# A change to a kernel

A Trainium2 kernel in Tile. Each change is traced through the code before it is run; then its result is given, and at the end why.

## The inputs

From the reference program:

~~~python
D_MODEL = 1024
BATCH = 1
SEQ = 512
DEPTH = 1
RET_HEADS = 4
RET_DK = 128
RET_DV = 256
RET_CHUNK = 128
ROPE_BASE = 10000.0
ATT_PATTERNS = ((128, 1), (512, 4), (2048, 16))
ATT_GROUPS = 3
ATT_HEADS_PER_GROUP = 4
ATT_HEADS = ATT_GROUPS * ATT_HEADS_PER_GROUP
ATT_DH = 128
ATT_QBLOCK = 128
REL_BUCKETS = 32
REL_MAX_EXACT = REL_BUCKETS // 2
REL_MAX_DIST = 2048
N_EXPERTS = 32
TOP_K = 4
D_EXPERT = D_MODEL
SWIGLU_LIMIT = 7.0
SWIGLU_ALPHA = 1.702
MOE_BLOCK = 128
EPS = 1e-6
GN_EPS = 1e-5
RET_QK_W = RET_HEADS * RET_DK
RET_V_W = RET_HEADS * RET_DV
ATT_W = ATT_HEADS * ATT_DH
ATT_OUT_W = ATT_HEADS_PER_GROUP * ATT_DH
IN_SPLITS = (RET_QK_W, RET_QK_W, RET_V_W, RET_V_W, ATT_W, ATT_W, ATT_W, D_MODEL, D_MODEL)
IN_W = 9728
kernel_name = "hybrid_retention_dilated_moe_block"
_drawn_inputs = setup_inputs
def setup_inputs(seed: int = 0) -> dict:
    key = jax.random.key(seed)
    ks = jax.random.split(key, 20)
    D, L, E, F = D_MODEL, DEPTH, N_EXPERTS, D_EXPERT
    nrm = jax.random.normal
    f32 = jnp.float32
    return {
        "x": nrm(ks[0], (BATCH, SEQ, D), f32),
        "c": nrm(ks[1], (BATCH, D), f32),
        "w_ada": nrm(ks[2], (L, D, 6 * D), f32) * (0.5 * D ** -0.5),
        "b_ada": nrm(ks[3], (L, 6 * D), f32) * 0.02,
        "g_mix": 1.0 + 0.02 * nrm(ks[4], (L, D), f32),
        "w_in": nrm(ks[5], (L, D, IN_W), f32) * D ** -0.5,
        "rel_bias": nrm(ks[6], (REL_BUCKETS, ATT_HEADS), f32) * 0.2,
        "w_ret_o": nrm(ks[7], (L, RET_V_W, D), f32) * RET_V_W ** -0.5,
        "w_att_o": nrm(ks[8], (L, ATT_OUT_W, D), f32) * ATT_OUT_W ** -0.5,
        "w_o": nrm(ks[9], (L, D, D), f32) * D ** -0.5,
        "g_ffn": 1.0 + 0.02 * nrm(ks[10], (L, D), f32),
        "w_router": nrm(ks[11], (L, D, E), f32) * D ** -0.5,
        "b_router": nrm(ks[12], (L, E), f32) * 0.01,
        "w_mlp1": nrm(ks[13], (L, E, D, 2 * F), f32) * D ** -0.5,
        "b_mlp1": nrm(ks[14], (L, E, 2 * F), f32) * 0.01,
        "w_mlp2": nrm(ks[15], (L, E, F, D), f32) * F ** -0.5,
        "b_mlp2": nrm(ks[16], (L, E, D), f32) * 0.01,
        "g_final": 1.0 + 0.02 * nrm(ks[17], (D,), f32),
    }
def setup_inputs(seed=0):
    import zlib
    import numpy as np
    out = dict(_drawn_inputs(seed))
    spreads = {}
    factors = {'g_mix': 5.731,
     'rel_bias': 5.897,
     'g_ffn': 3.877,
     'b_router': 6.305,
     'b_mlp1': 8.0,
     'b_mlp2': 64.0,
     'g_final': 8.449}
    for name, (base, spread) in spreads.items():
        noise = np.random.default_rng([zlib.crc32(name.encode()), seed]).standard_normal(out[name].shape)
        drawn = base * np.exp(spread * noise) if base else spread * noise
        out[name] = __import__('jax').numpy.asarray(drawn.astype(out[name].dtype))
    for name, factor in factors.items():
        out[name] = (out[name] * factor).astype(out[name].dtype)
    return out
~~~

## The kernel

This version passes the check below. Parts that the changes do not touch are left out, as marked.

~~~python
import math
from contextlib import ExitStack
import numpy as np
import concourse.bass as bass
import concourse.tile as tile
import concourse.bacc as bacc
from concourse import mybir
from concourse.bass import ds
F32 = mybir.dt.float32
F32R = mybir.dt.float32r
BF = mybir.dt.bfloat16
I32 = mybir.dt.int32
U32 = mybir.dt.uint32
AF = mybir.ActivationFunctionType
OP = mybir.AluOpType
AX = mybir.AxisListType
PSUM = bass.MemoryType.PSUM
P = 128
D = 1024
S = 512
KC = 8
NT = 4
E = 32
CAP = 96
F2 = 2048
EPS = 1e-6
# ... lines 27 to 30 left out
NRA = 5
NRB = 3
NRC = 4
LH = 6
LL = 4
POOL_SET = (3, 11, 19)
ROWS = S + P
# ... lines 38 to 43 left out
def _constants():
# ... lines 45 to 52 left out
    dec = []
# ... lines 54 to 57 left out
    oh = np.zeros((33, 896), np.float32)
    def put(base, t, dist, valid):
        if valid:
            oh[int(_bucket(dist)), base + t] = 1.0
        else:
            oh[32, base + t] = 1.0
    for t in range(384):
        d = 255 - t
        put(0, t, max(d, 0), 0 <= d <= 128)
    for t in range(256):
        m = 127 - t
        put(384, t, 4 * max(m, 0), m >= 0)
# ... lines 70 to 76 stand in the diff
    m[:, 352:384] = np.arange(32)[None, :]
    m[:, 384] = np.arange(P)
# ... lines 79 to 86 stand in the diff
    V, A, G, PE, SP = nc.vector, nc.scalar, nc.gpsimd, nc.tensor, nc.sync
    dbg = dbg or {}
    top = ExitStack()
    cp = top.enter_context(tc.tile_pool(name="const", bufs=1))
    wr = top.enter_context(tc.tile_pool(name="wr", bufs=NRA))
    hlx = ExitStack()
    hl = hlx.enter_context(tc.tile_pool(name="hl", bufs=4))
    def dram(ap, off, dims):
# ... lines 95 to 101 stand in the diff
    mhalf = cp.tile([P, 1], F32, name="mhalf")
    G.memset(mhalf, -0.5)
    xn2 = nc.dram_tensor("s_h2", [ROWS, D], F32).ap()
    acc = nc.dram_tensor("s_acc", [ROWS, D], F32).ap()
    modr = nc.dram_tensor("s_mod", [1, 4096], F32).ap()
    btab = nc.dram_tensor("s_bias", [4, 896], F32).ap()
    stA = [nc.dram_tensor(f"s_sta{h}", [S, 2], F32).ap() for h in range(4)]
    stB = [nc.dram_tensor(f"s_stb{h}", [S, 2], F32).ap() for h in range(4)]
    wada, win = a["w_ada"], a["w_in"]
    def load_cols(src, ncols, col0, n, t, kc=KC, eng=SP):
        eng.dma_start(t, dram(src, col0, [[ncols, P], [P * ncols, kc], [1, n]]))
    def rms_cols(ss, n, eps, pool, eng=V):
        r = pool.tile([P, 2], F32, name="rms", bufs=4)
        eng.tensor_scalar(r[:, 0:1], ss, 1.0 / n, eps, op0=OP.mult, op1=OP.add)
        G.tensor_tensor(r[:, 1:2], r[:, 0:1], mhalf, op=OP.pow)
        return r[:, 1:2]
    p1 = ExitStack()
    psA = p1.enter_context(tc.tile_pool(name="psA", bufs=2, space=PSUM))
    ph = p1.enter_context(tc.tile_pool(name="hT", bufs=1, side="right", reuse_waits="tile"))
# ... lines 121 to 138 left out
    def want(key, src, ncols, col0, kc=KC):
# ... lines 140 to 149 left out
    def split(key, kc=KC, pool=hl, eng=V):
        raw = fetch(key)
        hi = pool.tile([P, KC, P], F32R, name="w_hi", tag="hi")
        lo = pool.tile([P, KC, P], F32R, name="w_lo", tag="lo")
# ... lines 154 to 156 left out
    def unit(key, mh, ml, kc=KC):
        hi, lo = split(key, kc)
        ps = psA.tile([P, S], F32, name="pp", tag="pp")
# ... lines 160 to 164 left out
    def unit_tok(key0, key1, order, v):
        raw = [fetch(key0), fetch(key1)]
        halves = []
        for q in range(2):
            hi = hl.tile([P, 4, 2, P], F32R, name="w_hi", tag="hi")
            lo = hl.tile([P, 4, 2, P], F32R, name="w_lo", tag="lo")
# ... lines 171 to 189 left out
        for kc in range(KC):
# ... lines 191 to 196 left out
        pb_ = psA.tile([P, S], F32, name="pb", tag="pt")
# ... lines 198 to 227 left out
    first.enter_context(tc.manual_schedule(engines={mybir.EngineType.DVE, mybir.EngineType.PE, mybir.EngineType.Activation}))
    qk0 = [(base, g, 0) for base in (AQ, AK) for g in range(3)]
    with ExitStack() as s0:
        p0 = s0.enter_context(tc.tile_pool(name="p0", bufs=1, side="right", reuse_waits="tile"))
        hx = s0.enter_context(tc.tile_pool(name="hx", bufs=2, side="right", reuse_waits="tile"))
# ... lines 233 to 261 left out
        def modulate(p):
# ... lines 263 to 268 left out
            for kc in (2 * p, 2 * p + 1):
                A.activation(hTh[:, kc], xnT[:, kc], AF.Identity, bias=sh[:, kc:kc + 1], scale=gm[:, kc:kc + 1])
                ht.append(p0.tile([P, S], F32, name="ht", bufs=2))
# ... lines 272 to 281 left out
        def products(p, us):
            for u in us:
                hi, lo = w0[u]
# ... lines 285 to 298 left out
        for t in range(NT):
            for q in range(2):
                pt = psA.tile([P, 4, P], F32, name="pt", tag="pt")
# ... lines 302 to 309 left out
        def split0(u, eng=V):
            pool = hl if u < 4 else hx
            hi = pool.tile([P, KC, P], F32R, name="w_hi", tag="hi")
            lo = pool.tile([P, KC, P], F32R, name="w_lo", tag="lo")
# ... lines 314 to 335 left out
        ada_pe(3, 0, None, ac)
        ada_pe(3, 1, None, ad)
        modulate(3)
        products(2, range(5, 6))
        products(3, range(6))
    first.close()
# ... lines 342 to 347 stand in the diff
    bias = p1c.tile([P, 4, 512], F32, name="bias")
    def bias_tiles():
        with ExitStack() as sb:
            pb = sb.enter_context(tc.tile_pool(name="pb", bufs=1, side="right", reuse_waits="tile"))
            rel = pb.tile([33, 12], F32, name="rel")
            G.memset(rel, NEG)
            G.dma_start(rel[0:32], a["rel_bias"])
            bk = pb.tile([33, 896], F32, name="bk")
            G.dma_start(bk, a["k_bucket"])
            bv = pb.tile([4, 896], F32, name="bv")
            for g, (c0, n) in enumerate(((0, 384), (384, 256), (640, 256))):
                pv = psA.tile([P, S], F32, name="pv", tag="pt")
# ... lines 360 to 366 stand in the diff
            G.dma_start(flip, a["k_flip"])
            for h in range(4):
                pv = psA.tile([P, S], F32, name="pv", tag="pt")
                PE.matmul(pv, flip, bf[:, h], start=True, stop=True)
                V.tensor_copy(bias[:, h], pv)
    def p_order(ap):
        return ap.rearrange("p (a t) -> p t a", t=4)
    for h in range(4):
# ... lines 375 to 383 left out
        for g in range(3):
            ps = pu[3 + g] if h == 0 else unit((AK, g, h), hTh, hTl)
            k = p1w.tile([P, S], F32, name=f"k{g}")
            if g:
                V.tensor_copy(k.rearrange("p (t a) -> p t a", t=4), p_order(ps))
            else:
                V.tensor_copy(k, ps)
# ... lines 391 to 397 stand in the diff
                ps = psA.tile([P, 2, 256], F32, name="sc", tag="ps")
            lo = max(n - 1, 0)
            w = (n + 1 - lo) * P
            PE.matmul(ps[:, n % 2, 256 - w:], qT[0][:, n * P:(n + 1) * P], kT[0][:, lo * P:(n + 1) * P],
                      start=True, stop=True)
            V.scalar_tensor_tensor(s[:, n, 256 - w:], ps[:, n % 2, 256 - w:], SCALE, bias[:, h, 256 - w:256],
                                   op0=OP.mult, op1=OP.add)
# ... lines 405 to 411 left out
        st = p1w.tile([P, 8, 2], F32, name="st")
# ... lines 413 to 449 left out
        for b0 in range(0, len(blocks), 4):
            grp = blocks[b0:b0 + 4]
            pt = psA.tile([P, NT, P], F32, name="pt", tag="pt")
# ... lines 453 to 468 left out
        ada_row(h)
    s1.close()
    if "att" in dbg:
        SP.dma_start(dbg["att"].rearrange("(h p) t -> p h t", p=P), atH.bitcast(F32))
        SP.dma_start(dbg["att_l"].rearrange("(h p) t -> p h t", p=P), atL.bitcast(F32))
    rp = p1.enter_context(tc.tile_pool(name="rp", bufs=1, side="right", reuse_waits="tile"))
# ... lines 475 to 487 stand in the diff
    G.dma_start(xn2[S:], z)
    def gates(h, yn):
        for c in range(2):
            ps = unit((RG, h, c), hTh, hTl)
            sg = p2w.tile([P, S], F32, name="sg")
            A.activation(sg, ps, AF.Sigmoid)
            V.tensor_mul(sg, sg, ps)
            pt = psA.tile([P, NT, P], F32, name="pt", tag="pt")
# ... lines 496 to 501 left out
    for h in range(4):
# ... lines 503 to 518 left out
            ps = psA.tile([P, S], F32, name="rs", tag="ps")
# ... lines 520 to 524 left out
        for i in range(NT):
# ... lines 526 to 530 left out
            bs = p2w.tile([P, 6], F32, name="bs")
# ... lines 532 to 536 left out
            V.tensor_scalar(yn[:, i], y, mv[:, 0:1], mv[:, 3:4], op0=OP.subtract, op1=OP.mult)
        gates(h, yn)
        ada_row(4 + h)
    s2.close()
    if "ret" in dbg:
        SP.dma_start(dbg["ret"].rearrange("(h p) t -> p h t", p=P), rtH.bitcast(F32))
    s3 = ExitStack()
    mpx = ExitStack()
    mp = mpx.enter_context(tc.tile_pool(name="mp", bufs=1))
    mw = s3.enter_context(tc.tile_pool(name="mw", bufs=2, side="right", reuse_waits="tile"))
    wrt = mp.tile([P, KC, E], F32, name="wrt")
    brt = mp.tile([P, E], F32, name="brt")
    wrg = mp.tile([P, KC, E], F32, name="wrg")
    G.dma_start(wrt, a["w_router"].rearrange("o (k p) e -> p (o k) e", p=P))
    G.dma_start(brt, bcast(a["b_router"], 0, E))
    mgH = mp.tile([P, KC, S], F32R, name="mgH")
    mgL = mp.tile([P, KC, S], F32R, name="mgL")
    for m in range(KC):
        ps = unit((GB, m), hTh, hTl)
        sb_ = mw.tile([P, S], F32, name="sgb", bufs=1)
        A.activation(sb_, ps, AF.Sigmoid)
        ps = unit((GA, m), hTh, hTl)
        sa_ = mw.tile([P, S], F32, name="sga", bufs=1)
        A.activation(sa_, ps, AF.Sigmoid)
        ps = unit(("wb", m), atH, atL, 4)
        V.tensor_mul(sb_, sb_, ps)
        ps = unit(("wa", m), rtH, rtL)
# ... lines 564 to 576 left out
    wb = mx.enter_context(tc.tile_pool(name="wrB", bufs=NRB, side="right", reuse_waits="tile"))
    rt = mx.enter_context(tc.tile_pool(name="rt", bufs=1, side="right", reuse_waits="tile"))
    rk1 = rt.tile([P, NT, E], F32, name="rk1")
    aux = rt.tile([P, NT, E, 6], BF, name="aux")
    selb = rt.tile([P, NT, E], BF, name="selb")
    trib = rt.tile([P, 2, P], BF, name="trib")
    V.tensor_copy(trib[:, 0], misc[:, 128:256])
    V.memset(trib[:, 1], 1.0)
    V.tensor_copy(aux[:, :, :, 0], misc[:, 384:385].to_broadcast([P, NT * E]).rearrange("p (t e) -> p t e", t=NT))
    for t in range(NT):
# ... lines 587 to 595 stand in the diff
        if kc % 2 == 0:
            w = wr.tile([P, 2, D], F32, name="w_o", tag="wr")
            SP.dma_start(w, dram(a["w_o"], kc * P * D, [[D, P], [P * D, 2], [1, D]]))
        pl = hl if kc < 4 else hl2
        hi = pl.tile([P, D], F32R, name="wo_hi", tag="hi")
        lo = pl.tile([P, D], F32R, name="wo_lo", tag="lo")
        A.activation(hi, w[:, kc % 2], AF.Copy)
        V.tensor_sub(lo, w[:, kc % 2], hi.bitcast(F32))
        wo.append((hi, lo))
    rows3 = q1.tile([P, 3, D], F32, name="rows3")
    for i in range(3):
        G.dma_start(rows3[:, i], bcast(modr, i * D, D))
    gtA, shF, gF = (rows3[:, i] for i in range(3))
    mcol = cp.tile([P, 2, KC], F32, name="mcol")
    G.dma_start(mcol, dram(modr, D, [[1, P], [D, 2], [P, KC]]))
    iota32 = misc[:, 352:384]
    def router_consts():
        V.tensor_tensor(wrg, wrt, mcol[:, 1, :, None].to_broadcast([P, KC, E]), op=OP.mult)
        pl = psB.tile([P, E], F32, name="pl", tag="ms")
        for kc in range(KC):
            PE.matmul(pl, mcol[:, 0, kc:kc + 1].to_broadcast([P, P]), wrt[:, kc], start=(kc == 0), stop=(kc == KC - 1))
        V.tensor_add(brt, pl, brt)
    def gemm(ts):
        o = {(t, n): psB.tile([P, 512], F32, name="o", tag="o", bufs=4) for t in ts for n in range(2)}
        for kc in range(KC):
            for t in ts:
                rows_t = slice(t * P, (t + 1) * P)
                for n in range(2):
                    hi, lo = (g[:, n * 512:(n + 1) * 512] for g in wo[kc])
                    PE.matmul(o[t, n], mgH[:, kc, rows_t], hi, start=(kc == 0), stop=False)
# ... lines 626 to 654 stand in the diff
            SP.dma_start(dbg["lg"][rows_t], lg)
        m8 = q2.tile([P, 8], F32, name="m8")
        V.max(m8, lg)
        i8 = q2.tile([P, 8], U32, name="i8")
        V.max_index(i8, m8, lg)
        i4 = q2.tile([P, 4], F32, name="i4")
        V.tensor_copy(i4, i8[:, :4])
        oh = q2.tile([P, 4, E], F32, name="oh4", bufs=1)
        V.tensor_tensor(oh, iota32[:, None, :].to_broadcast([P, 4, E]), i4[:, :, None].to_broadcast([P, 4, E]),
                        op=OP.is_equal)
        sel = q2.tile([P, E], F32, name="sel", bufs=1)
        V.tensor_reduce(sel, oh.rearrange("p k e -> p e k"), axis=AX.X, op=OP.add)
        V.tensor_copy(selb[:, t], sel)
# ... lines 668 to 676 stand in the diff
        V.tensor_tensor(oh, oh, e4[:, :, None].to_broadcast([P, 4, E]), op=OP.mult)
        gt = q2.tile([P, 2, E], F32, name="gt", bufs=1)
        V.tensor_reduce(gt[:, 1], oh.rearrange("p k e -> p e k"), axis=AX.X, op=OP.add)
        V.tensor_scalar(gt[:, 0], gt[:, 1], nm[:, 0:1], None, op0=OP.mult)
        V.tensor_copy(aux[:, t, :, 3], gt[:, 0])
# ... lines 682 to 731 stand in the diff
        return hi
    def low(src, hi, pool):
# ... lines 734 to 740 stand in the diff
                        op=OP.is_equal)
        return oh
    def slot_sum(oh, aux_e):
        ps = psC.tile([CAP, 8], F32, name="psl", tag="sl", bufs=1)
# ... lines 745 to 751 stand in the diff
        G.tensor_add(sl[:, 7:8], sl[:, 0:1], sl[:, 1:2])
# ... lines 753 to 761 stand in the diff
        return idx, gate, xg
    def slots(rk_e, aux_e):
        return slot_rows(slot_sum(slot_hot(rk_e), aux_e))
    def turn_pe(xg, q):
        pt = psC.tile([P, 4, CAP], F32, name="pt", tag="pt", bufs=3)
        for i in range(4):
            c = 4 * q + i
            PE.transpose(pt[:, i], xg[:, c * P:(c + 1) * P], ident[:CAP, :CAP])
        return pt
# ... lines 771 to 780 stand in the diff
        ln = m2.tile([CAP, 256], F32, name="ln", bufs=1)
        V.tensor_scalar(ln, u[:, 1::2], 8.0, -6.0, op0=OP.min, op1=OP.max)
        sg = m2.tile([CAP, 256], F32, name="sg")
        A.activation(sg, gl, AF.Sigmoid, scale=1.702)
        return gl, ln, sg
    def swiglu_b(gl, ln, sg):
# ... lines 787 to 790 left out
    def finish(y, gate, idx):
        ys = m2.tile([CAP, D], F32, name="ys", tag="xy", bufs=1)
        for n in range(2):
            c = slice(n * 512, (n + 1) * 512)
            V.scalar_tensor_tensor(ys[:, c], y[n], gate, gtF[:CAP, c], op0=OP.mult, op1=OP.mult)
        G.indirect_dma_start(out=acc, out_offset=bass.IndirectOffsetOnAxis(ap=idx[:, :1], axis=0), in_=ys,
                             in_offset=None, compute_op=OP.add)
    def overflow_list():
        pc = psC.tile([E, E], F32, name="pc", tag="pt", bufs=3)
        for t in range(NT):
            PE.matmul(pc, trib[:, 1, :E], selb[:, t], start=(t == 0), stop=(t == NT - 1))
        cn = m1.tile([E, 4, E], F32, name="cn")
        V.tensor_scalar(cn[:, 0], pc, float(CAP), None, op0=OP.is_gt)
        for b in range(2, 6):
            V.scalar_tensor_tensor(cn[:, 0], pc, float(b * CAP), cn[:, 0], op0=OP.is_gt, op1=OP.add)
        V.memset(cn[:, 2], 1.0)
        V.tensor_tensor_scan(cn[:, 1], cn[:, 2], cn[:, 0], 0.0, op0=OP.mult, op1=OP.add)
        V.tensor_scalar(cn[:, 2], cn[:, 1], misc[:E, 384:385], None, op0=OP.is_le)
        V.tensor_mul(cn[:, 3], cn[:, 2], cn[:, 1])
        le = m1.tile([E, 8], F32, name="le")
        V.tensor_reduce(le[:, 0:1], cn[:, 2], axis=AX.X, op=OP.add)
        V.tensor_reduce(le[:, 3:4], cn[:, 3], axis=AX.X, op=OP.max)
        V.tensor_sub(le[:, 4:5], misc[:E, 384:385], le[:, 3:4])
        V.tensor_scalar(le[:, 1:2], le[:, 4:5], 1.0, float(CAP), op0=OP.add, op1=OP.mult)
# ... lines 815 to 876 stand in the diff
            if kind == "A":
# ... lines 878 to 885 stand in the diff
                xh, xl = X[e]
# ... lines 887 to 907 stand in the diff
                y = state["y", e]
                B_ = state[st]
# ... lines 910 to 916 stand in the diff
            prep_hi(i + LH)
            prep_lo(i + LL)
            if kind == "A":
                if q == 2 and st:
                    B_ = state[st - 1]
                    B_["ah"] = m2.tile([P, 2, CAP], F32R, name="ah")
# ... lines 923 to 930 stand in the diff
                    turn_copy(state["xp", q - 1], q - 1, *X[e + 1])
                if st == 0 and q == 3:
                    state[0]["av"] = swiglu_b(*swiglu_a(state[0]["u"]))
            else:
                if st + 1 < nstep:
                    N_ = state[st + 1]
# ... lines 937 to 940 left out
                if j == 3 and q == 1:
                    finish(y, SL[e][1], SL[e][0])
                if st == nstep - 2 and q == 1:
                    B_ = state[st + 1]
                    B_["pt"] = psC.tile([P, 2, CAP], F32, name="pt", tag="pt", bufs=3)
                    for k in range(2):
                        PE.transpose(B_["pt"][:, k], B_["av"][:, k * P:(k + 1) * P], ident[:CAP, :CAP])
                    B_["ah"] = m2.tile([P, 2, CAP], F32R, name="ah")
# ... lines 949 to 954 stand in the diff
    with tc.For_i(0, extra) as it:
        ev = nc.values_load(li[0:1, ds(it, 1), 0:1], min_val=0, max_val=E - 1)
        bo = m1.tile([P, 1], F32, name="bo")
        V.tensor_copy(bo, lb[:, ds(it, 1), 1:2])
        rke = m1.tile([P, NT], F32, name="rke")
# ... lines 960 to 966 stand in the diff
        bb2 = wc.tile([1, D], F32, name="bb2", tag="wc")
        SP.dma_start(bb2, a["b_mlp2"][0, ds(ev, 1)])
        xT = wc.tile([P, KC, CAP], F32, name="xT", tag="wc")
        for q in range(2):
            pt = psC.tile([P, 4, CAP], F32, name="pt", tag="pt", bufs=3)
            for i in range(4):
# ... lines 973 to 976 left out
        for j in range(4):
# ... lines 978 to 986 left out
            pt = psC.tile([P, 2, CAP], F32, name="pt", tag="pt", bufs=3)
# ... lines 988 to 990 left out
            V.tensor_copy(aT, pt)
            w = wb.tile([P, 2, D], F32, name="w_x2", tag="wb")
            SP.dma_start(w, w2[0, ds(ev, 1)].rearrange("o (k p) n -> p (o k) n", p=P)[:, 2 * j:2 * j + 2])
            for k in range(2):
                for n in range(2):
                    c = slice(n * 512, (n + 1) * 512)
# ... lines 997 to 1003 stand in the diff
        ss = m2.tile([P, 1], F32, name="ss")
        A.activation(at[:, 1], at[:, 0], AF.Square, accum_out=ss)
        r = rms_cols(ss, D, EPS, m2)
        V.scalar_tensor_tensor(at[:, 0], at[:, 0], r, gfin, op0=OP.mult, op1=OP.mult)
        SP.dma_start(out[0, t * P:(t + 1) * P], at[:, 0])
    s5.close()
# ... lines 1010 to 1027 left out
~~~

## The check

Each version is built for the chip and then run in the instruction-level simulator with its race detector on. The run must end, and the outputs must be finite and agree with the reference within bounds. A version can fail by a data race, a semaphore race, a deadlock, NaN or inf, wrong values, a read of memory that it has not written, or a refusal by the build. The simulator fills memory that was never written with NaN and refuses most reads of bytes that still belong to an earlier tile. Tile gives a tile its slot at its first write; tiles of one tag take their slots in the order in which the code first writes them, while other ready work may be reordered; a deadlock over slots is found when the kernel is built.

## Change 1, to the kernel above

~~~diff
--- before.py
+++ after.py
@@ -70,7 +70,7 @@
         put(640, t, 4 * max(m, 0), m >= 0 and m % 4 == 0)
     c["k_bucket"] = oh
     c["k_flip"] = np.ascontiguousarray(np.eye(P, dtype=np.float32)[::-1])
-    m = np.zeros((P, 420), np.float32)
+    m = np.zeros((P, 394), np.float32)
     m[:, 0:128] = np.eye(P)
     m[:, 128:256] = (np.arange(P)[:, None] < np.arange(P)[None, :])
     m[:, 256:352] = np.arange(1, 97)[None, :]
@@ -79,8 +79,12 @@
     m[:, 385] = S + np.arange(P)
     m[:, 386] = -(S + np.arange(P))
     m[:, 387] = np.arange(P) % 32
-    m[:64, 388:420] = np.tile(np.eye(32), (2, 1))
+    for r in range(6):
+        m[[r, 32 + r], 388 + r] = 1.0
+    m[6, 388:392] = 1.0
     c["k_misc"] = m
+    c["k_odd"] = np.zeros((32, 512), np.float32)
+    c["k_odd"][6, 1::2] = 1.0
     return c
 def body(tc, a, out, dbg=None, stop=None):
     nc = tc.nc
@@ -95,7 +99,7 @@
         return bass.AP(tensor=ap.tensor, offset=ap.offset + off, ap=dims)
     def bcast(ap, off, n, parts=P):
         return dram(ap, off, [[0, parts], [1, n]])
-    misc = cp.tile([P, 420], F32, name="misc")
+    misc = cp.tile([P, 394], F32, name="misc")
     ident = misc[:, 0:128]
     ones_r = cp.tile([P, P], F32, name="ones_r")
     G.memset(ones_r, 1.0)
@@ -342,6 +346,11 @@
     attp = p1.enter_context(tc.tile_pool(name="attp", bufs=1, side="right", reuse_waits="tile"))
     atH = attp.tile([P, 4, S], F32R, name="atH")
     atL = attp.tile([P, 4, S], F32R, name="atL")
+    p2c = p1.enter_context(tc.tile_pool(name="p2c", bufs=1, side="right", reuse_waits="tile"))
+    rope = p2c.tile([P, 2, S], F32, name="rope")
+    G.dma_start(rope, a["k_rope"])
+    dec = p2c.tile([P, 4, S], F32, name="dec")
+    G.dma_start(dec, a["k_decay"])
     s1 = ExitStack()
     p1c = s1.enter_context(tc.tile_pool(name="p1c", bufs=1, side="right", reuse_waits="tile"))
     p1w = s1.enter_context(tc.tile_pool(name="p1w", bufs=2, side="right", reuse_waits="tile"))
@@ -360,7 +369,7 @@
                 PE.matmul(pv[:4, :n], rel[:, 4 * g:4 * g + 4], bk[:, c0:c0 + n], start=True, stop=True)
                 V.tensor_copy(bv[:, c0:c0 + n], pv[:4, :n])
             G.dma_start(btab, bv)
-            bf = pb.tile([P, 4, 512], F32, name="bf")
+            bf = p1w.tile([P, 4, 512], F32, name="bf", tag="s", bufs=1)
             for c0, n, o in ((0, 256, 0), (384, 128, 256), (640, 128, 384)):
                 G.dma_start(bf[:, :, o:o + n], dram(btab, c0, [[1, P], [896, 4], [1, n]]))
             flip = pb.tile([P, P], F32, name="flip")
@@ -391,7 +400,7 @@
             kT.append(k)
         if h == 0:
             bias_tiles()
-        s = p1w.tile([P, 8, 256], F32, name="s", bufs=1)
+        s = p1w.tile([P, 8, 256], F32, name="s", tag="s", bufs=1)
         G.memset(s[:, 0, 0:P], NEG)
         for n in range(NT):
             if n % 2 == 0:
@@ -475,13 +484,8 @@
     rtH = rp.tile([P, KC, S], F32R, name="rtH")
     rtL = rp.tile([P, KC, S], F32R, name="rtL")
     s2 = ExitStack()
-    p2c = s2.enter_context(tc.tile_pool(name="p2c", bufs=1, side="right", reuse_waits="tile"))
     p2w = s2.enter_context(tc.tile_pool(name="p2w", bufs=2, side="right", reuse_waits="tile"))
     SP.dma_start(misc[:, 128:], a["k_misc"][:, 128:])
-    rope = p2c.tile([P, 2, S], F32, name="rope")
-    G.dma_start(rope, a["k_rope"])
-    dec = p2c.tile([P, 4, S], F32, name="dec")
-    G.dma_start(dec, a["k_decay"])
     z = wr.tile([P, D], F32, name="z", tag="wr")
     G.memset(z, 0.0)
     G.dma_start(acc[S:], z)
@@ -587,9 +591,10 @@
         G.memset(aux[:, t, :, 1], float(P * t))
     G.memset(aux[:, :, :, 2], 1.0)
     s4 = ExitStack()
-    psB = s4.enter_context(tc.tile_pool(name="psB", bufs=2, space=PSUM, reuse_waits="tile"))
+    psx = ExitStack()
+    psB = psx.enter_context(tc.tile_pool(name="psB", bufs=2, space=PSUM, reuse_waits="tile"))
+    q2 = s4.enter_context(tc.tile_pool(name="q2", bufs=2, side="right", reuse_waits="tile"))
     q1 = s4.enter_context(tc.tile_pool(name="q1", bufs=1, side="right", reuse_waits="tile"))
-    q2 = s4.enter_context(tc.tile_pool(name="q2", bufs=2, side="right", reuse_waits="tile"))
     hl2 = mpx.enter_context(tc.tile_pool(name="hl2", bufs=4, reuse_waits="tile"))
     wo = []
     for kc in range(KC):
@@ -626,29 +631,55 @@
                     PE.matmul(o[t, n], mgL[:, kc, rows_t], hi, start=False, stop=False)
                     PE.matmul(o[t, n], mgH[:, kc, rows_t], lo, start=False, stop=(kc == KC - 1))
         return o
-    def residual(t, oo):
+    w1, w2 = a["w_mlp1"], a["w_mlp2"]
+    nstep = 4 * E
+    order = []
+    for st in range(nstep + 1):
+        if st < nstep:
+            order += [("A", st, q) for q in range(4)]
+        if st:
+            order += [("B", st - 1, k) for k in range(2)]
+    tiles = [order[i] for i in range(0, len(order), 2)]
+    loaded, his, los = {}, {}, {}
+    def load(i, pool, tag):
+        kind, st, q = tiles[i]
+        e, j = divmod(st, 4)
+        w = pool.tile([P, 2048], F32, name="w_moe", tag=tag)
+        if kind == "A":
+            src = dram(w1, e * D * F2 + q * 2 * P * F2 + j * 512, [[F2, P], [P * F2, 4], [1, 512]])
+            SP.dma_start(w.rearrange("p (k n) -> p k n", k=4), src)
+        else:
+            src = dram(w2, e * D * D + j * 2 * P * D, [[D, P], [P * D, 2], [1, D]])
+            SP.dma_start(w.rearrange("p (k n) -> p k n", k=2), src)
+        loaded[i] = w
+    ring = [(wr, "wr")] * NRA + [(wb, "wb")] * NRB
+    x1s, rs, ohr = {}, {}, {}
+    def load_x(t, n):
+        xt = q2.tile([P, 512], F32, name="xt")
+        SP.dma_start(xt, a["x"][0, t * P:(t + 1) * P, n * 512:(n + 1) * 512])
+        return xt
+    def residual(t, n, o, xt, ss):
+        if n == 0:
+            x1s[t] = q2.tile([P, D], F32, name="x1", bufs=3)
+        c = slice(n * 512, (n + 1) * 512)
+        V.tensor_mul(x1s[t][:, c], o, gtA[:, c])
+        V.tensor_add(x1s[t][:, c], x1s[t][:, c], xt)
+    def turn(t, n):
+        pt = psB.tile([P, NT, P], F32, name="pt", tag="pt")
+        for i in range(4):
+            PE.transpose(pt[:, i], x1s[t][:, n * 512 + i * P:n * 512 + (i + 1) * P], ident)
+        x1T = q2.tile([P, 4, P], F32, name="x1T", bufs=1)
+        A.activation(x1T, pt, AF.Copy)
+        return x1T
+    def square(t, n, o, ss):
+        A.activation(o, x1s[t][:, n * 512:(n + 1) * 512], AF.Square, accum_out=ss[:, n:n + 1])
+    def logits(n, x1T, pl):
+        for k in range(4):
+            PE.matmul(pl, x1T[:, k], wrg[:, 4 * n + k], start=(n == 0 and k == 0), stop=(n == 1 and k == 3))
+    def route(t, ss, pl):
         rows_t = slice(t * P, (t + 1) * P)
-        xt = q2.tile([P, D], F32, name="xt")
-        SP.dma_start(xt, a["x"][0, rows_t])
-        x1 = q2.tile([P, D], F32, name="x1")
-        x1T = q2.tile([P, KC, P], F32, name="x1T", bufs=1)
-        ss = q2.tile([P, 4], F32, name="ss")
-        for n in range(2):
-            c = slice(n * 512, (n + 1) * 512)
-            o = oo[t, n]
-            V.tensor_mul(x1[:, c], o, gtA[:, c])
-            V.tensor_add(x1[:, c], x1[:, c], xt[:, c])
-            pt = psB.tile([P, NT, P], F32, name="pt", tag="pt")
-            for i in range(4):
-                PE.transpose(pt[:, i], x1[:, n * 512 + i * P:n * 512 + (i + 1) * P], ident)
-            A.activation(x1T[:, 4 * n:4 * n + 4], pt, AF.Copy)
-            A.activation(xt[:, c], x1[:, c], AF.Square, accum_out=ss[:, n:n + 1])
-            for kc in range(4 * n, 4 * n + 4):
-                if kc == 0:
-                    pl = psB.tile([P, E], F32, name="pl", tag="ms")
-                PE.matmul(pl, x1T[:, kc], wrg[:, kc], start=(kc == 0), stop=(kc == KC - 1))
         V.tensor_add(ss[:, 2:3], ss[:, 0:1], ss[:, 1:2])
-        r = rms_cols(ss[:, 2:3], D, EPS, q2)
+        r = rs[t] = rms_cols(ss[:, 2:3], D, EPS, q2)
         lg = q2.tile([P, E], F32, name="lg", bufs=1)
         V.scalar_tensor_tensor(lg, pl, r, brt, op0=OP.mult, op1=OP.add)
         if "lg" in dbg:
@@ -668,9 +699,13 @@
         pr = psB.tile([P, E], F32, name="pr", tag="ms")
         for tt in range(t + 1):
             PE.matmul(pr, trib[:, 0 if tt == t else 1], selb[:, tt], start=(tt == 0), stop=(tt == t))
-        V.scalar_tensor_tensor(rk1[:, t], pr, 1.0, sel, op0=OP.add, op1=OP.mult)
         nm = q2.tile([P, 2], F32, name="nm")
         V.tensor_scalar(nm[:, 0:1], m8[:, 0:1], -1.0, None, op0=OP.mult)
+        V.scalar_tensor_tensor(rk1[:, t], pr, 1.0, sel, op0=OP.add, op1=OP.mult)
+        ohr[t] = q2.tile([P, CAP], F32, name="ohr")
+        V.tensor_scalar(ohr[t], iota96, rk1[:, t, 0:1], r, op0=OP.is_equal, op1=OP.mult)
+        return m8, nm, oh
+    def gate(t, m8, nm, oh):
         e4 = q2.tile([P, 4], F32, name="e4")
         A.activation(e4, m8[:, :4], AF.Exp, bias=nm[:, 0:1], accum_out=nm[:, 1:2])
         V.reciprocal(nm[:, 0:1], nm[:, 1:2])
@@ -682,50 +717,74 @@
         V.tensor_sub(gt[:, 1], gt[:, 0], aux[:, t, :, 3])
         V.tensor_copy(aux[:, t, :, 4], gt[:, 1])
         V.tensor_sub(aux[:, t, :, 5], gt[:, 1], aux[:, t, :, 4])
-        SP.dma_start(acc[rows_t], x1)
-        V.scalar_tensor_tensor(xt, x1, r, gF, op0=OP.mult, op1=OP.mult)
-        V.tensor_add(xt, xt, shF)
-        SP.dma_start(xn2[rows_t], xt)
+    def h_rows(t, n, last=False):
+        c = slice(n * 512, (n + 1) * 512)
+        hb = q2.tile([P, 512], F32, name="hb")
+        if last:
+            A.activation(hb, x1s[t][:, c], AF.Copy, scale=rs[t])
+            G.tensor_tensor(hb, hb, gF[:, c], op=OP.mult)
+        else:
+            V.scalar_tensor_tensor(hb, x1s[t][:, c], rs[t], gF[:, c], op0=OP.mult, op1=OP.mult)
+        G.tensor_tensor(hb, hb, shF[:, c], op=OP.add)
+        return hb
+    def h_store(t, n, hb):
+        SP.dma_start(xn2[t * P:(t + 1) * P, n * 512:(n + 1) * 512], hb)
+    def x1_store(t):
+        SP.dma_start(acc[t * P:(t + 1) * P], x1s[t])
+    def gather0(t, xp, kcs=range(KC)):
+        for kc in kcs:
+            PE.matmul(xp[kc // 4][:, kc % 4], x1s[t][:, kc * P:(kc + 1) * P], ohr[t], start=(t == 0 and kc % 4 == 0),
+                      stop=(t == NT - 1), skip_group_check=True)
+    def token_tile(t, o):
+        ss = q2.tile([P, 4], F32, name="ss")
+        pl = psB.tile([P, E], F32, name="pl", tag="ms")
+        for n in range(2):
+            residual(t, n, o[t, n], load_x(t, n), ss)
+            x1T = turn(t, n)
+            square(t, n, o[t, n], ss)
+            logits(n, x1T, pl)
+        m8, nm, oh = route(t, ss, pl)
+        x1_store(t)
+        for n in range(2):
+            h_store(t, n, h_rows(t, n))
+        gate(t, m8, nm, oh)
+    iota96 = misc[:, 256:352]
     o01 = gemm((0, 1))
     router_consts()
-    residual(0, o01)
+    token_tile(0, o01)
     o2 = gemm((2,))
-    residual(1, o01)
-    o3 = gemm((3,))
-    residual(2, o2)
-    residual(3, o3)
-    s4.close()
+    token_tile(1, o01)
+    for i in range(len(ring)):
+        load(i, *ring[i])
+    main = ExitStack()
+    xt3 = [load_x(3, n) for n in range(2)]
+    token_tile(2, o2)
+    main.enter_context(tc.manual_schedule())
+    ss3 = q2.tile([P, 4], F32, name="ss")
+    pl3 = psB.tile([P, E], F32, name="pl", tag="ms")
+    o3 = [psB.tile([P, 512], F32, name="o", tag="o", bufs=4) for _ in range(2)]
+    xp0 = [psB.tile([P, 4, CAP], F32, name="xp", tag="o", bufs=4) for _ in range(2)]
+    def gemm3(n, kcs):
+        rows_t = slice(3 * P, 4 * P)
+        for kc in kcs:
+            hi, lo = (g[:, n * 512:(n + 1) * 512] for g in wo[kc])
+            PE.matmul(o3[n], mgH[:, kc, rows_t], hi, start=(kc == 0), stop=False)
+            PE.matmul(o3[n], mgL[:, kc, rows_t], hi, start=False, stop=False)
+            PE.matmul(o3[n], mgH[:, kc, rows_t], lo, start=False, stop=(kc == KC - 1))
+    gemm3(0, range(5))
+    gather0(0, xp0)
+    gemm3(0, range(5, KC))
+    residual(3, 0, o3[0], xt3[0], ss3)
+    gemm3(1, range(5))
+    x1T = turn(3, 0)
+    square(3, 0, o3[0], ss3)
+    gemm3(1, range(5, KC))
+    logits(0, x1T, pl3)
     mpx.close()
     hlx.close()
     s5 = ExitStack()
-    psC = s5.enter_context(tc.tile_pool(name="psC", bufs=2, space=PSUM, reuse_waits="tile"))
+    hm = s5.enter_context(tc.tile_pool(name="hm", bufs=1, reuse_waits="tile"))
     wc = s5.enter_context(tc.tile_pool(name="wrC", bufs=NRC, reuse_waits="tile"))
-    hm = s5.enter_context(tc.tile_pool(name="hm", bufs=1, reuse_waits="tile"))
-    m1 = s5.enter_context(tc.tile_pool(name="m1", bufs=1, side="right", reuse_waits="tile"))
-    m2 = s5.enter_context(tc.tile_pool(name="m2", bufs=2, side="right", reuse_waits="tile"))
-    gtF = m1.tile([P, D], F32, name="gtF")
-    G.dma_start(gtF, bcast(modr, 3 * D, D))
-    sel64 = m1.tile([64, E], F32R, name="sel64")
-    V.tensor_copy(sel64, misc[:64, 388:420])
-    bs = []
-    for nm_, n in (("b_mlp1", F2), ("b_mlp2", D)):
-        raw = wr.tile([64, n], F32, name="b_raw", tag="wr")
-        for hh in range(2):
-            G.dma_start(raw[32 * hh:32 * hh + 32], a[nm_][0])
-        if n == F2:
-            V.tensor_scalar(raw[:, 1::2], raw[:, 1::2], 1.0, None, op0=OP.add)
-        b_ = m1.tile([64, n], F32R, name="b_hl" + nm_)
-        V.tensor_copy(b_, raw)
-        V.tensor_sub(b_[32:64], raw[32:64], b_[32:64].bitcast(F32))
-        bs.append(b_)
-    b1s, b2s = bs
-    w1, w2 = a["w_mlp1"], a["w_mlp2"]
-    ring = [0]
-    pools = [(wr, "wr")] * NRA + [(wb, "wb")] * NRB + [(wc, "wc")] * NRC
-    def raw_tile():
-        pl, tag = pools[ring[0] % len(pools)]
-        ring[0] += 1
-        return pl.tile([P, 2048], F32, name="w_moe", tag=tag)
     def high(src):
         hi = hm.tile([P, 1024], F32R, name="w_hi", bufs=LH + 2)
         A.activation(hi, src, AF.Copy)
@@ -734,7 +793,79 @@
         lo = hm.tile([P, 1024], F32R, name="w_lo", bufs=LL + 2)
         (G if pool else V).tensor_tensor(lo, src, hi.bitcast(F32), op=OP.subtract)
         return lo
-    iota96 = misc[:, 256:352]
+    def part(i):
+        return loaded[i // 2][:, (i % 2) * 1024:(i % 2) * 1024 + 1024]
+    def prep_hi(i):
+        if i < len(order):
+            his[i] = high(part(i))
+            if i % 24 in POOL_SET:
+                los[i] = low(part(i), his[i], True)
+    def prep_lo(i):
+        if i >= len(order):
+            return
+        if i % 24 not in POOL_SET:
+            los[i] = low(part(i), his[i], False)
+        if i % 2:
+            del loaded[i // 2]
+            k = i // 2 + len(ring)
+            if k < len(tiles):
+                load(k, *ring[k % len(ring)])
+    residual(3, 1, o3[1], xt3[1], ss3)
+    gather0(1, xp0, range(0, 6))
+    x1T = turn(3, 1)
+    gather0(1, xp0, range(6, KC))
+    square(3, 1, o3[1], ss3)
+    x1_store(3)
+    for k in range(NRC):
+        load(len(ring) + k, wc, "wc")
+    ring += [(wc, "wc")] * NRC
+    low_first = hm.tile([P, 1024], F32R, name="w_lo", bufs=LL + 2)
+    prep_hi(0)
+    gather0(2, xp0, range(0, 4))
+    logits(1, x1T, pl3)
+    gather0(2, xp0, range(4, KC))
+    V.tensor_tensor(low_first, part(0), his[0].bitcast(F32), op=OP.subtract)
+    los[0] = low_first
+    r3 = route(3, ss3, pl3)
+    hb3 = [h_rows(3, n, True) for n in range(2)]
+    prep_hi(1)
+    gather0(3, xp0)
+    gate(3, *r3)
+    prep_lo(1)
+    for n in range(2):
+        h_store(3, n, hb3[n])
+    s4.close()
+    m2 = s5.enter_context(tc.tile_pool(name="m2", bufs=2, side="right", reuse_waits="tile"))
+    m1 = s5.enter_context(tc.tile_pool(name="m1", bufs=1, side="right", reuse_waits="tile"))
+    def x_tiles():
+        xh = m2.tile([P, KC, CAP], F32R, name="xh")
+        xl = m2.tile([P, KC, CAP], F32R, name="xl")
+        return xh, xl
+    X = {0: x_tiles()}
+    xm = m2.tile([P, KC, CAP], F32, name="xm", tag="xy", bufs=1)
+    for kp in range(0, KC, 2):
+        for kc in (kp, kp + 1):
+            src, gc, sc_ = xp0[kc // 4][:, kc % 4], mcol[:, 1, kc:kc + 1], mcol[:, 0, kc:kc + 1]
+            A.activation(X[0][0][:, kc], src, AF.Identity, bias=sc_, scale=gc)
+            V.tensor_scalar(xm[:, kc], src, gc, sc_, op0=OP.mult, op1=OP.add)
+        V.tensor_sub(X[0][1][:, kp:kp + 2], xm[:, kp:kp + 2], X[0][0][:, kp:kp + 2].bitcast(F32))
+    psx.close()
+    psC = s5.enter_context(tc.tile_pool(name="psC", bufs=2, space=PSUM, reuse_waits="tile"))
+    sel6 = m1.tile([64, 6], F32R, name="sel6")
+    G.tensor_copy(sel6, misc[:64, 388:394])
+    braw = m1.tile([32, 512], F32, name="braw")
+    SP.dma_start(braw, a["k_odd"])
+    bhls = {}
+    def bias_load(e):
+        SP.dma_start(braw[0:4], dram(a["b_mlp1"], e * F2, [[512, 4], [1, 512]]))
+        SP.dma_start(braw[4:6], dram(a["b_mlp2"], e * D, [[512, 2], [1, 512]]))
+    def bias_split(e):
+        b = bhls[e] = m1.tile([64, 512], F32R, name="bhl", bufs=2)
+        A.activation(b[0:32], braw, AF.Copy)
+        V.tensor_sub(b[32:64], braw, b[0:32].bitcast(F32))
+    def bias_mm(ps, e, r, start, stop):
+        PE.matmul(ps, sel6[:, r:r + 1].to_broadcast([64, CAP]), bhls[e], start=start, stop=stop)
+    gtF = m1.tile([P, D], F32, name="gtF")
     def slot_hot(rk_e):
         oh = m2.tile([P, NT, CAP], BF, name="oh", bufs=1)
         V.tensor_tensor(oh, iota96[:, None, :].to_broadcast([P, NT, CAP]), rk_e[:, :, None].to_broadcast([P, NT, CAP]),
@@ -745,7 +876,7 @@
         for t in range(NT):
             PE.matmul(ps[:, :6], oh[:, t], aux_e[:, t], start=(t == 0), stop=(t == NT - 1))
         return ps
-    def slot_rows(ps):
+    def slot_rows(ps, fetch_rows=True):
         sl = m2.tile([CAP, 10], F32, name="sl")
         A.activation(sl[:, :6], ps[:, :6], AF.Copy)
         G.tensor_scalar(sl[:, 6:7], sl[:, 2:3], misc[:CAP, 386:387], misc[:CAP, 385:386], op0=OP.mult, op1=OP.add)
@@ -753,9 +884,11 @@
         idx = m2.tile([CAP, 1], I32, name="idx", bufs=4)
         G.tensor_add(sl[:, 9:10], sl[:, 6:7], sl[:, 7:8])
         G.tensor_copy(idx, sl[:, 9:10])
-        xg = m2.tile([CAP, D], F32, name="xg", tag="xy", bufs=1)
-        G.indirect_dma_start(out=xg, out_offset=None, in_=xn2,
-                             in_offset=bass.IndirectOffsetOnAxis(ap=idx[:, :1], axis=0))
+        xg = None
+        if fetch_rows:
+            xg = m2.tile([CAP, D], F32, name="xg", tag="xy", bufs=1)
+            G.indirect_dma_start(out=xg, out_offset=None, in_=xn2,
+                                 in_offset=bass.IndirectOffsetOnAxis(ap=idx[:, :1], axis=0))
         G.tensor_add(sl[:, 8:9], sl[:, 3:4], sl[:, 4:5])
         gate = m2.tile([CAP, 1], F32, name="gate", bufs=4)
         G.tensor_add(gate, sl[:, 8:9], sl[:, 5:6])
@@ -771,10 +904,6 @@
     def turn_copy(pt, q, xh, xl):
         A.activation(xh[:, 4 * q:4 * q + 4], pt, AF.Copy)
         V.tensor_sub(xl[:, 4 * q:4 * q + 4], pt, xh[:, 4 * q:4 * q + 4].bitcast(F32))
-    def x_tiles():
-        xh = m2.tile([P, KC, CAP], F32R, name="xh")
-        xl = m2.tile([P, KC, CAP], F32R, name="xl")
-        return xh, xl
     def swiglu_a(u):
         gl = m2.tile([CAP, 256], F32, name="gl", bufs=1)
         V.tensor_scalar(gl, u[:, ::2], 7.0, None, op0=OP.min)
@@ -815,62 +944,17 @@
         V.tensor_copy(le[:, 2:3], cn[:, 1, E - 1:E])
         ld = nc.dram_tensor("s_list", [E, 3], F32).ap()
         G.dma_start(ld, le[:, 0:3])
-        lb = m1.tile([P, E, 3], F32, name="lb")
-        G.dma_start(lb.rearrange("p a b -> p (a b)"), bcast(ld, 0, 3 * E))
-        li = m1.tile([1, E, 3], I32, name="li")
-        V.tensor_copy(li, lb[0:1])
-        return lb, li
-    nstep = 4 * E
-    order = []
-    for st in range(nstep + 1):
-        if st < nstep:
-            order += [("A", st, q) for q in range(4)]
-        if st:
-            order += [("B", st - 1, k) for k in range(2)]
-    tiles = []
-    for i in range(0, len(order), 2):
-        tiles.append(order[i])
-    loaded, his, los = {}, {}, {}
-    def load(i):
-        kind, st, q = tiles[i]
-        e, j = divmod(st, 4)
-        w = raw_tile()
-        if kind == "A":
-            src = dram(w1, e * D * F2 + q * 2 * P * F2 + j * 512, [[F2, P], [P * F2, 4], [1, 512]])
-            SP.dma_start(w.rearrange("p (k n) -> p k n", k=4), src)
-        else:
-            src = dram(w2, e * D * D + j * 2 * P * D, [[D, P], [P * D, 2], [1, D]])
-            SP.dma_start(w.rearrange("p (k n) -> p k n", k=2), src)
-        loaded[i] = w
-    def part(i):
-        return loaded[i // 2][:, (i % 2) * 1024:(i % 2) * 1024 + 1024]
-    def prep_hi(i):
-        if i < len(order):
-            his[i] = high(part(i))
-            if i % 24 in POOL_SET:
-                los[i] = low(part(i), his[i], True)
-    def prep_lo(i):
-        if i >= len(order):
-            return
-        if i % 24 not in POOL_SET:
-            los[i] = low(part(i), his[i], False)
-        if i % 2:
-            del loaded[i // 2]
-            if i // 2 + len(pools) < len(tiles):
-                load(i // 2 + len(pools))
-    for i in range(len(pools)):
-        load(i)
-    state = {}
-    X = {}
-    SL = {0: slots(rk1[:, :, 0], aux[:, :, 0])}
-    X[0] = x_tiles()
-    for q in range(2):
-        turn_copy(turn_pe(SL[0][2], q), q, *X[0])
-    with tc.manual_schedule():
-        for i in range(LH):
+        return ld
+    lb = m1.tile([P, E, 3], F32, name="lb")
+    li = m1.tile([1, E, 3], I32, name="li")
+    state, SL = {}, {}
+    bias_load(0)
+    for i in range(1, LH):
+        if i > 1:
             prep_hi(i)
-            if i < LL:
-                prep_lo(i)
+        if 1 < i < LL:
+            prep_lo(i)
+    if True:
         for i, (kind, st, q) in enumerate(order):
             e, j = divmod(st, 4)
             hi, lo = his.pop(i), los.pop(i)
@@ -878,8 +962,6 @@
                 if q == 0:
                     S_ = state[st] = {}
                     S_["u"] = psC.tile([CAP, 512], F32, name="u", tag="u")
-                    PE.matmul(S_["u"], sel64[:, e:e + 1].to_broadcast([64, CAP]), b1s[:, j * 512:(j + 1) * 512],
-                              start=True, stop=False)
                     if j == 0:
                         state["y", e] = [psC.tile([CAP, 512], F32, name="y", tag="y") for _ in range(2)]
                 u = state[st]["u"]
@@ -887,21 +969,29 @@
                 for k in range(2):
                     kc = 2 * q + k
                     c = slice(k * 512, (k + 1) * 512)
-                    PE.matmul(u, xh[:, kc], hi[:, c], start=False, stop=False)
+                    PE.matmul(u, xh[:, kc], hi[:, c], start=(kc == 0), stop=False)
                     PE.matmul(u, xh[:, kc], lo[:, c], start=False, stop=False)
-                    PE.matmul(u, xl[:, kc], hi[:, c], start=False, stop=(kc == KC - 1))
+                    PE.matmul(u, xl[:, kc], hi[:, c], start=False, stop=False)
+                if q == 3:
+                    bias_mm(u, e, j, False, True)
                 if q == 1 and st:
                     B_ = state[st - 1]
                     B_["pt"] = psC.tile([P, 2, CAP], F32, name="pt", tag="pt", bufs=3)
                     for k in range(2):
                         PE.transpose(B_["pt"][:, k], B_["av"][:, k * P:(k + 1) * P], ident[:CAP, :CAP])
-                if st == 6 and q == 0:
-                    lb, li = overflow_list()
-                if j == 1 and e + 1 < E:
+                if q == 0:
+                    if st == 6:
+                        ld = overflow_list()
+                    if st == 9:
+                        G.dma_start(lb.rearrange("p a b -> p (a b)"), bcast(ld, 0, 3 * E))
+                    if st == 14:
+                        V.tensor_copy(li, lb[0:1])
+                nx = 0 if st == 0 else e + 1
+                if j == 1 and nx < E or st == 0:
                     if q == 0:
-                        state["oh"] = slot_hot(rk1[:, :, e + 1])
+                        state["oh"] = slot_hot(rk1[:, :, nx])
                     if q == 2:
-                        state["ps"] = slot_sum(state["oh"], aux[:, :, e + 1])
+                        state["ps"] = slot_sum(state["oh"], aux[:, :, nx])
                 if j == 3 and e + 1 < E and q < 2:
                     state["xp", q] = turn_pe(SL[e + 1][2], q)
             else:
@@ -910,7 +1000,7 @@
                 for n in range(2):
                     c = slice(n * 512, (n + 1) * 512)
                     if j == 0 and q == 0:
-                        PE.matmul(y[n], sel64[:, e:e + 1].to_broadcast([64, CAP]), b2s[:, c], start=True, stop=False)
+                        bias_mm(y[n], e, 4 + n, True, False)
                     PE.matmul(y[n], B_["ah"][:, q], hi[:, c], start=False, stop=False)
                     PE.matmul(y[n], B_["ah"][:, q], lo[:, c], start=False, stop=False)
                     PE.matmul(y[n], B_["al"][:, q], hi[:, c], start=False, stop=(j == 3 and q == 1))
@@ -923,8 +1013,15 @@
                     B_["al"] = m2.tile([P, 2, CAP], F32R, name="al")
                     A.activation(B_["ah"], B_["pt"], AF.Copy)
                     V.tensor_sub(B_["al"], B_["pt"], B_["ah"].bitcast(F32))
-                if j == 1 and q == 3 and e + 1 < E:
-                    SL[e + 1] = slot_rows(state["ps"])
+                if st == 0 and q == 0:
+                    bias_split(0)
+                    G.dma_start(gtF, bcast(modr, 3 * D, D))
+                if j == 1 and q == 1 and e + 1 < E:
+                    bias_load(e + 1)
+                if j == 3 and q == 3 and e + 1 < E:
+                    bias_split(e + 1)
+                if q == 3 and (j == 1 and nx < E or st == 0):
+                    SL[nx] = slot_rows(state["ps"], nx > 0)
                 if j == 3 and e + 1 < E and 1 <= q <= 2:
                     if q == 1:
                         X[e + 1] = x_tiles()
@@ -949,6 +1046,7 @@
                     B_["al"] = m2.tile([P, 2, CAP], F32R, name="al")
                     A.activation(B_["ah"], B_["pt"], AF.Copy)
                     V.tensor_sub(B_["al"], B_["pt"], B_["ah"].bitcast(F32))
+    main.close()
     gfin = wr.tile([P, D], F32, name="gfin", tag="wr")
     SP.dma_start(gfin, bcast(a["g_final"], 0, D))
     extra = nc.values_load(li[0:1, 0, 2:3], min_val=0, max_val=E)
@@ -960,7 +1058,7 @@
         V.tensor_scalar(rke, rk1[:, :, ds(ev, 1)].rearrange("p t o -> p (t o)"), bo, None, op0=OP.subtract)
         axe = m1.tile([P, NT, 6], BF, name="axe")
         V.tensor_copy(axe, aux[:, :, ds(ev, 1), :].rearrange("p t o c -> p t (o c)"))
-        idx, gate, xg = slots(rke, axe)
+        idx, gate_, xg = slots(rke, axe)
         bb1 = wc.tile([1, F2], F32, name="bb1", tag="wc")
         SP.dma_start(bb1, a["b_mlp1"][0, ds(ev, 1)])
         V.tensor_scalar(bb1[:, 1::2], bb1[:, 1::2], 1.0, None, op0=OP.add)
@@ -997,7 +1095,7 @@
                     if j == 0 and k == 0:
                         PE.matmul(y[n], ones_r[0:1, :CAP], bb2[:, c], start=True, stop=False)
                     PE.matmul(y[n], aT[:, k], w[:, k, c], start=False, stop=(j == 3 and k == 1))
-        finish(y, gate, idx)
+        finish(y, gate_, idx)
     for t in range(NT):
         at = wb.tile([P, 2, D], F32, name="at", tag="wb")
         SP.dma_start(at[:, 0], acc[t * P:(t + 1) * P])
~~~

### Trace

1. The hunks, in order.
- `k_misc`/`misc` go from 420 to 394 columns. Columns 388:394 hold a six-column selector, and `k_odd` [32,512] is new.
- `rope` and `dec` move up into `p2c` under `p1`. `bf` moves into `p1w` under tag "s", shared with `s`.
- `psB` gets its own stack `psx`. `q2` and `q1` swap order.
- The weight order, `load` and `ring` move up. `residual` is split into `load_x`, `residual`, `turn`, `square`, `logits`, `route`, `gate`, `h_rows` and stores. `xt` becomes [P,512], and `x1` gets bufs=3.
- `ohr` and `gather0` build expert 0's rows by matmul into `xp0`, PSUM tag "o", bufs=4.
- Token tile 3 becomes a hand-ordered stream under `main`. `mpx` and `hlx` close inside it.
- Biases go through `braw`, `bhl`, `sel6` and `bias_mm`. Expert 0's slots are computed at st 0 without a gather.
- The overflow list is split over st 6, 9 and 14. `gate` is renamed `gate_` in the tail loop.

2. Selector. `m[[r, 32 + r], 388 + r] = 1.0` picks the high and low row of bias r. `m[6, 388:392] = 1.0` adds row 6, which is 1 at odd columns, to the four `b_mlp1` pieces. `braw` rows 0 to 3 hold `b_mlp1`, rows 4 and 5 hold `b_mlp2`, and rows 6 to 31 come from `k_odd`. Row 38 is 1 - 1 = 0. That equals the former `+1` on odd columns. All 64 rows of `bhl` are written before `bias_mm` reads them.

3. Bias timing. `bias_split(0)` is at st 0, q 0, and its first use is at q 3. `bias_load(e + 1)` is at j 1, `bias_split(e + 1)` at j 3, q 3. With bufs=2, split 2 (st 7) takes the slot of bias 0, whose last uses are at st 3, q 3 and the first B of st 0. The split's two SBUF inputs, `braw` and `b[0:32]`, both start at partition 0. Closed.

4. `bf` and `s`. Both are 4*512*4 = 8*256*4 = 8192 bytes. `bf` is last read by the flip matmuls inside `bias_tiles()`, and `s` is first written afterwards with `G.memset(s[:, 0, 0:P], NEG)`. One slot serves them in that order. `p2c` adds 12 KiB during attention while 8 KiB leaves `pb`; the total cannot be formed because other tiles are left out.

5. PSUM of `psB`: "o" 4, "pt" 2, "ms" 2, eight banks. `psC`: u 2, y 2, pt 3, sl 1, eight banks. `gather0` starts only at t=0 with kc 0 and 4. The Trainium skill's PSUM page says a `first_mm` matmul clears the bits of its whole bank, and that a later matmul without it overwrites where the bit is clear. So kc 1, 2, 3 overwrite at t=0 and add at t=1 to 3. Values are x1 times r, and `mcol` then gives gain and shift. Closed.

6. Does `mpx.close()` come too early? `logits(1, ...)` reads `wrg` and `route(3, ...)` reads `brt`, both from `mp`, after the close. If `hl` holds only its two printed tags it is 32 KiB, and `mp` starts behind it. `low_first` is the first tile named in `hm`; if layout follows that order, `w_lo` takes 24 KiB and the first two `w_hi` slots end at 32 KiB. Then only `prep_hi(2)`, after `route(3)`, would reach `brt`. Whether Tile accepts the late reads depends on builder behaviour that is not printed, so this remains a possible fault.

7. `ohr` has bufs=2. `ohr[2]` is written in `token_tile(2)` and needs `ohr[0]`, which `gather0(0, xp0)` reads later. Does the gather need anything behind `ohr[2]`? In code order it comes after the `pr` matmul of tile 2, which precedes the `ohr[2]` write. By itself this can resolve if TensorE runs on while VectorE waits. What else the gather needs is the next question.

8. Slots of tag "o", four of them. First writes are in code order: o01 four tiles, o2 two, then `o3[0]` (`gemm3(0, range(5))`), `xp0[0]` and `xp0[1]` (`gather0(0, xp0)`), and `o3[1]`. `o3[0]` and `xp0[0]` can take the two slots of token tile 1. When `xp0[1]` is first written, the others held are o2[0], o2[1], `o3[0]` and `xp0[0]`. So `xp0[1]` needs one o2 tile released. (`o3[0]` is no candidate: its `square` comes after the rest of `gemm3(0, ...)`, which follows the gather on TensorE.)

9. What releases o2[n]? Its last accessor is `square(2, n, ...)`, reading `x1s[2]` after `V.tensor_add(x1s[t][:, c], x1s[t][:, c], xt)`. That add needs the `xt` of tile 2, half n.

10. Slots of tag "xt". `xt = q2.tile([P, 512], F32, name="xt")` has no bufs of its own, so `q2` gives it 2. Uses run as follows: tile 0 halves 0 and 1, tile 1 halves 0 and 1, then `xt3 = [load_x(3, n) for n in range(2)]`, and only then `token_tile(2, o2)` with its two `load_x(2, n)`. First writes of one tag keep code order, so both `xt3` tiles are written before either tile of token tile 2. They fill both slots. `xt` (2,0) must wait for an `xt3` tile to be released.

11. What releases `xt3[0]`? The add in `residual(3, 0, o3[0], xt3[0], ss3)`. It reads `o3[0]` after `gemm3(0, range(5, KC))`, which stands behind `gather0(0, xp0)` in the TensorE order fixed by `main.enter_context(tc.manual_schedule())`. Its `x1s[3]` also needs the slot of `x1s[0]`, which the same gather reads. `xt3[1]` is released later still, after `gemm3(1, ...)`.

12. The chain closes. `gather0(0)` for kc 4 needs a slot held by o2. o2 is freed by `square(2, n)`, which needs `xt` of token tile 2. That load needs a slot held by `xt3`, freed by `residual(3, 0)`, which needs the rest of `gemm3(0)`, behind `gather0(0)`. Could reordering break it? Token tile 2 is outside the manual part, but each link is a slot or a data dependency, and the TensorE link is fixed by the manual order. Loading tile 2's `xt` first would break it, but the order within tag "xt" forbids that.

13. Remaining places. Ring: loads 0 to 7 go to wr and wb, 8 to 11 to wc, and `prep_lo(1)` then loads 12 into `ring[0]`; consistent. `rms` has bufs=4 for `rs[0..3]`. `li` is filled at st 14, before `values_load`. `gate_` reaches `finish`. `xm` is released before the first `xg`, at st 1.

14. Forecast. The slot cycle through "xt" (2 slots, with the tile 3 prefetch written ahead of tile 2's loads) and "o" (4 slots) holds on every schedule and is met while the kernel is being built. The late reads of `wrg` and `brt`, and the two `ohr` slots, are only possible faults. The expected outcome is a deadlock over slots found by the build.

Verdict before the run: it deadlocks (chance of passing: 5 in 100).

### Result

The version deadlocked.

~~~text
DeadlockException: Deadlock detected!
Tile xt_5296 (needed by I-5297, InstDMACopy from kernel.py::659) is waiting for a slot of tag 'xt' (without tag= or offset=, a tile's tag is its name) of pool 'q2' (bufs=2); all of that tag's slots are held by xt_5290, xt_5292.
Tile xp_5382 (needed by I-5402, InstMatmult from kernel.py::736) is waiting for a slot of tag 'o' of pool 'psB' (bufs=4); all of that tag's slots are held by o_5144, o_5145, o_5379, xp_5381.
If the tiles on a line above must be live at the same time, raise bufs= for their tag or give some of them another tag.
  line 1122, in kernel: with tile.TileContext(nc) as tc:
~~~

## Trying a fix

Steps 8 to 12 found this cycle. xt_5296 is tile 2's first load, held off by xt_5290 and xt_5292 from `xt3`; xp_5382 is `xp0[1]`, with o_5144 and o_5145 the o2 tiles, o_5379 `o3[0]` and xp_5381 `xp0[0]`.

~~~diff
--- before.py
+++ after.py
@@ -758,6 +758,6 @@
         load(i, *ring[i])
     main = ExitStack()
+    token_tile(2, o2)
     xt3 = [load_x(3, n) for n in range(2)]
-    token_tile(2, o2)
     main.enter_context(tc.manual_schedule())
     ss3 = q2.tile([P, 4], F32, name="ss")
~~~

Tile 2's loads now take the slots freed by tile 1. Its adds and squares then release o2 for `xp0[1]`, and `xt3` follows before the manual stream. No buffer or byte is added. `ohr[2]` still waits for `gather0(0, xp0)`, but that gather needs only the o2 squares, which precede it. The late reads of `wrg` and `brt` after `mpx.close()` were hidden by this deadlock and are the main remaining risk. Chance of passing: 70 in 100.

The patched version deadlocked.

~~~text
DeadlockException: Deadlock detected!
  line 1122, in kernel: with tile.TileContext(nc) as tc:
~~~

### A second try, on top of the first

The lines naming xt_5296 and xp_5382 are gone, so the first cause was right; a deadlock that it hid shows. The message names only line 1122 and no full tag, which points to reused bytes of a closed pool. After `mpx.close()` the change still reads `wrg` and `brt`. `w_hi` takes 8 * 4 = 32 KiB, as likely does `hl`; if `w_hi` is laid out first, `low_first` lands on `brt`. Its subtraction then waits for `route(3, ss3, pl3)`, the last reader of `brt`, which stands behind it in VectorE's manual order. Both tiles need a pool that outlives `mpx`. Closing `mpx` later would stack `hm` and `wc`, 88 KiB, above it; `rt` costs no bytes while `mp` is open. No other printed late read was found.

~~~diff
--- before.py
+++ after.py
@@ -550,8 +550,5 @@
     mw = s3.enter_context(tc.tile_pool(name="mw", bufs=2, side="right", reuse_waits="tile"))
     wrt = mp.tile([P, KC, E], F32, name="wrt")
-    brt = mp.tile([P, E], F32, name="brt")
-    wrg = mp.tile([P, KC, E], F32, name="wrg")
     G.dma_start(wrt, a["w_router"].rearrange("o (k p) e -> p (o k) e", p=P))
-    G.dma_start(brt, bcast(a["b_router"], 0, E))
     mgH = mp.tile([P, KC, S], F32R, name="mgH")
     mgL = mp.tile([P, KC, S], F32R, name="mgL")
@@ -581,4 +578,7 @@
     wb = mx.enter_context(tc.tile_pool(name="wrB", bufs=NRB, side="right", reuse_waits="tile"))
     rt = mx.enter_context(tc.tile_pool(name="rt", bufs=1, side="right", reuse_waits="tile"))
+    brt = rt.tile([P, E], F32, name="brt")
+    wrg = rt.tile([P, KC, E], F32, name="wrg")
+    G.dma_start(brt, bcast(a["b_router"], 0, E))
     rk1 = rt.tile([P, NT, E], F32, name="rk1")
     aux = rt.tile([P, NT, E, 6], BF, name="aux")
~~~

`hm` and `wc` now cover only tiles whose last use stands before their first writes, so the manual order cannot oppose those waits, whichever tag of `hm` is laid out first. `rt` grows by 1152 bytes and `mp` shrinks by as much; only the expert phase carries them in addition, where the printed tiles leave room. The cause is inferred from a message without tile names, so another hidden order or a later fault remains the main risk. Chance of passing: 66 in 100.

The patched version passed the check.

The run confirms that the two moves together pass; the patched version was not run on a chip. It does not prove that `low_first` overlapped `brt`: the size of `hl` and the layout order in `hm` are guesses at left-out lines and unprinted rules. The patch cures the fault for the check. It gives up the tile 3 prefetch ahead of tile 2's loads, and `rt` holds 1152 bytes longer.

## Why change 1 failed

Two rules decide the case. For the first deadlock, the check's text states that tiles of one tag are first written in code order; a later tile's prefetch can thus hold slots that an earlier tile needs in order to let it go. Before the change, `residual` wrote each token tile's own `xt` and finished with it before the next tile's.

The second deadlock showed once the first was gone. Where a later pool with `reuse_waits="tile"` lies on the bytes of a closed pool, each of its tiles waits for the last use of the earlier tiles on its bytes, reads after the close included. If that last use stands behind the new write in the manual order of an engine, neither can go first. Before the change, `mpx.close()` came after `residual(3, o3)`, so `wrg` and `brt` had been read for the last time before a tile of `hm` could reuse their bytes. The late reads are printed; which tile of `hm` overlapped them is inferred. Moving both tiles to `rt` removes the late reads from the closed pool, and that version passed.

On a chip. The build stops while the instructions are being ordered, so no program exists and nothing reaches a chip.

The trace in hindsight. The forecast was right, by the right cause for the first deadlock: steps 8 to 12 decided it, and they hold.

Step 6 asked whether `mpx.close()` comes too early for the reads of `wrg` and `brt` after it, and left it as a possible fault. With only the `xt3` line moved, the build still deadlocked; with both tiles also in `rt`, it passed. That bears the doubt out, although step 6 supposed a layout in which only `prep_hi(2)`, after `route(3)`, would reach `brt`. The step should have tried the other layout order as well. The move to `rt` was not run without the move of `xt3`, and neither `brt` nor `wrg` was moved alone.

Step 7's two `ohr` slots are unchanged in the patched version, and it passed. Step 4 left its total unformed because of left-out lines; the patched version fits.

To carry over. When a prefetch of a later tile is moved ahead of an earlier tile's loads under the same tag, count the tag's slots and follow what frees the prefetched tiles; if they leave the earlier tile no slot, and their release waits, through another tag or a fixed engine order, on the earlier tile, the build deadlocks. When a pool is closed earlier, look for reads of its tiles after the close: under a fixed engine order, a new tile on those bytes may have to wait for a read that stands behind it.
